# A change to a kernel

A Trainium2 kernel in Tile for eight cores. Each change is traced through the code before it is run; then its result is given, and at the end why.

## The inputs

From the reference program:

~~~python
D_MODEL = 1024
BATCH = 1
SEQ = 256
DEPTH = 2
N_MIXERS = 2
HEAD_DIM = 64
MIX_WIDTH = D_MODEL
MEM_HEADS = 4
MEM_WIDTH = MEM_HEADS * HEAD_DIM
TOK_WIDTH = MIX_WIDTH - MEM_WIDTH
MEM_LEN = 256
S5_GROUP_CH = 16
S5_GROUPS = TOK_WIDTH // S5_GROUP_CH
S5_STATE = 64
DT_MIN = 0.001
DT_MAX = 0.1
MOBA_HEADS = TOK_WIDTH // HEAD_DIM
MOBA_BLOCK = 256
MOBA_TOPK = 3
Q_CHUNK = 32
FFN_HIDDEN = -(-(8 * D_MODEL) // (3 * 256)) * 256
N_S5_LAYERS = (DEPTH + 1) // 2
N_MOBA_LAYERS = DEPTH // 2
RMS_EPS = 1e-6
NEG_INF = -1e30
kernel_name = "hybrid_s5_moba_memory_trunk"
~~~

The reference program's inputs, by name, type and shape, before any split over the cores:

~~~text
x: bfloat16 [1, 256, 1024]
mem: bfloat16 [1, 256, 1024]
mem_norm_g: bfloat16 [1024]
w_mem_kv: bfloat16 [1024, 512]
mix_norm_g: bfloat16 [2, 1024]
s5_w_in: bfloat16 [1, 1024, 1024]
s5_lambda_re: bfloat16 [1, 48, 64]
s5_lambda_im: bfloat16 [1, 48, 64]
s5_log_dt: bfloat16 [1, 48]
s5_b_re: bfloat16 [1, 48, 64, 16]
s5_b_im: bfloat16 [1, 48, 64, 16]
s5_c_re: bfloat16 [1, 48, 16, 64]
s5_c_im: bfloat16 [1, 48, 16, 64]
s5_d: bfloat16 [1, 768]
s5_w_glu: bfloat16 [1, 768, 768]
s5_b_glu: bfloat16 [1, 768]
moba_w_in: bfloat16 [1, 1024, 2560]
w_out: bfloat16 [2, 1024, 1024]
ffn_norm_g: bfloat16 [2, 1024]
w_gate: bfloat16 [2, 1024, 2816]
w_up: bfloat16 [2, 1024, 2816]
w_down: bfloat16 [2, 2816, 1024]
final_norm_g: bfloat16 [1024]
~~~

## The kernel

This version passes the check below. Parts that the changes do not touch are left out, as marked.

~~~python
import numpy as np
import concourse.bass as bass
import concourse.tile as tile
from concourse import mybir
from concourse.masks import make_identity
BF = mybir.dt.bfloat16
F16 = mybir.dt.float16
F32 = mybir.dt.float32
ALU = mybir.AluOpType
ACTF = mybir.ActivationFunctionType
AX = mybir.AxisListType
ET = mybir.EngineType
ALL = ("core_a", "core_b", "hbm")
GROUPS = [list(range(8))]
EPS = 1e-6
MAGIC = 12582912.0
TWO_PI = 6.283185307179586
HT = ((0, 128), (128, 128), (256, 96))
def input_shard_spec():
    return {
        "mem": (None, ALL, None),
        "s5_lambda_re": (None, ALL, None),
# ... lines 23 to 34 left out
        "w_up": (None, None, ALL),
        "w_down": (None, ALL, None),
    }
def _core_table():
    slopes = 2.0 ** (-8.0 * (np.arange(12) + 1) / 12)
    t = np.zeros((8, 202), np.float32)
    for c in range(8):
        h0 = c + c // 2
        t[c, 0:2] = slopes[h0:h0 + 2]
        t[c, 2 + c] = 1.0
        na = 64 if c % 2 == 0 else 32
        t[c, 10:10 + na] = 1.0
        t[c, 106 + na:202] = 1.0
    return t
def _lane_table():
    p = np.arange(128)
    tok = 4 * (p % 32) + p // 32
    t = np.zeros((128, 32 + 128 + 256), np.float32)
    t[p, p % 16] = 1.0
    t[:, 32:160] = (p[:, None] % 32) == (p[None, :] % 32)
    d = tok[:, None] - tok[None, :]
    t[:, 160:288] = 128 + d
    t[:, 288:416] = np.where(d >= 0, d, 1e30)
    return t
def kernel(tc, ins, outs):
    nc = tc.nc
    V, A, P, T, S = nc.vector, nc.scalar, nc.gpsimd, nc.tensor, nc.sync
    out = outs[0]
    core_tab = nc.inline_tensor(_core_table(), name="core_tab")
    lane_tab = nc.inline_tensor(_lane_table(), name="lane_tab")
    x = ins["x"][0]
    mem = ins["mem"][0]
    def after(dma, ins_):
        if ins_ is not None:
            tc.add_manual_dep(dma.ins, ins_.ins.name, mybir.DependencyInfo(mybir.DependencyClass.Sync, mybir.DependencyReason.DATA), reason="load pacing")
        return dma
    with (
        tc.sbuf_pool(name="wts", bufs=1) as wp,
        tc.sbuf_pool(name="act", bufs=1) as sp,
        tc.sbuf_pool(name="rot", bufs=2) as rp,
        tc.psum_pool(name="ps", bufs=1) as pp,
    ):
        def sb(shape, dt, name):
            return sp.tile(shape, dt, name=name)
        def rot(shape, dt, tag, bufs=2):
            return rp.tile(shape, dt, name=tag, tag=tag, bufs=bufs)
        def ps_mm(shape, name, dt=F32):
            return pp.tile(shape, dt, name=name, tag="mm", bufs=4)
        def ps_tp(shape, name, dt=BF):
            return pp.tile(shape, dt, name=name, tag="tp", bufs=2)
        jk = pp.tile([128, 512], F32, name="jk", tag="jk", bufs=1)
        fill = wp.tile([128, 512], BF, name="fill")
        V.memset(fill[:], 0.0)
        def busy(n):
            for _ in range(n):
                T.matmul(jk[:], fill[:, 0:128], fill[:], start=True, stop=True)
        def ps_sm(shape, name, dt=F32):
            return pp.tile(shape, dt, name=name, tag="sm", bufs=1)
        def kcols(w, start, n):
            return w.rearrange("(k p) n -> p k n", p=128)[:, :, bass.ds(start, n)]
# ... lines 95 to 102 left out
        bglu = sb([96, 1], BF, "bglu")
        gfr = sb([4, 256], BF, "gfr")
        win = wp.tile([128, 8, 160], BF, name="win")
        wkv = wp.tile([128, 8, 96], BF, name="wkv")
        wglu = wp.tile([96, 8, 96], BF, name="wglu")
        wo = [wp.tile([128, 8, 128], BF, name=f"wo{l}") for l in range(2)]
        wgu = [wp.tile([128, 8, 2, 352], BF, name=f"wgu{l}") for l in range(2)]
        wd = [wp.tile([128, 3, 1024], BF, name=f"wd{l}") for l in range(2)]
        ctab = wp.tile([128, 202], F32, name="ctab")
        lane = wp.tile([128, 416], F32, name="lane")
        wmo = wp.tile([128, 8, 416], BF, name="wmo")
        gfin = wp.tile([128, 256], F32, name="gfin")
        S.dma_start(out=xm[32:64, :], in_=mem)
        A.dma_start(out=ldt[:], in_=ins["s5_log_dt"][0].rearrange("(a b) -> b a", b=2))
        A.dma_start(out=prow[0:3, :], in_=ins["s5_lambda_re"][0].rearrange("(a b) p -> a (b p)", b=2))
        A.dma_start(out=prow[3:6, :], in_=ins["s5_lambda_im"][0].rearrange("(a b) p -> a (b p)", b=2))
        A.dma_start(out=grow[0:16, :], in_=ins["mix_norm_g"].rearrange("l (k p) -> (l k) p", p=128))
        pid = nc.sync.partition_id()
        S.dma_start(out=xm[0:32, :], in_=x.rearrange("(h c j) n -> h j c n", h=2, j=4)[bass.ds(pid // 4, 1), bass.ds(pid % 4, 1)].rearrange("a b c n -> (a b c) n"))
        warm = sb([128, 1], F32, "warm")
        V.memset(warm[:], 0.0)
        A.activation(warm[:], warm[:], ACTF.Exp)
        for ri, sfx in enumerate(("re", "im")):
            S.dma_start(out=bc[:, ri], in_=ins["s5_b_" + sfx][0].rearrange("(a b) p c -> (b p) a c", b=2))
        S.dma_start(out=grow[16:24, :], in_=ins["mem_norm_g"].rearrange("(k p) -> k p", p=128))
        S.dma_start(out=grow[24:26, :], in_=ins["ffn_norm_g"][:, :])
        for ri, sfx in enumerate(("re", "im")):
            S.dma_start(out=cc[:, ri, 0, :], in_=ins["s5_c_" + sfx][0].rearrange("g c p -> (g c) p"))
        S.dma_start(out=d_t[:], in_=ins["s5_d"][0].rearrange("(a q) -> q a", a=3))
        S.dma_start(out=win[:, :, 0:96], in_=kcols(ins["s5_w_in"][0], pid * 96, 96))
        S.dma_start(out=ctab[:], in_=core_tab[bass.ds(pid, 1), :].to_broadcast([128, 202]))
        tail = []
        def paced(dep, out_, in_):
            d = S.dma_start(out=out_, in_=in_)
            after(d, dep)
            if len(tail) >= 6:
                after(d, tail[-6])
            tail.append(d)
        def load_mem(dep):
            paced(dep, win[:, :, 96:160], kcols(ins["s5_w_in"][0], (pid // 2) * 64 + 768, 64))
            paced(dep, wkv[:, :, 0:64], kcols(ins["w_mem_kv"], (pid // 2) * 64, 64))
            paced(dep, wkv[:, :, 64:96], kcols(ins["w_mem_kv"], pid * 32 + 256, 32))
            paced(dep, bglu[:], ins["s5_b_glu"].rearrange("o n -> n o"))
            paced(dep, wglu[:], ins["s5_w_glu"][0].rearrange("(k p) n -> p k n", p=96))
            for h in range(2):
                paced(dep, xo[:, h, :], x[128 * h:128 * h + 128, bass.ds(pid * 128, 128)].rearrange("(c j) n -> j c n", j=4))
        def load_wo(dep, l):
            paced(dep, wo[l][0:96, 0:4], ins["w_out"][l, 0:384].rearrange("(k p) n -> p k n", p=96))
            paced(dep, wo[l][0:96, 4:8], ins["w_out"][l, 384:768].rearrange("(k p) n -> p k n", p=96))
            paced(dep, wo[l][96:128], ins["w_out"][l, 768:1024].rearrange("(k p) n -> p k n", p=32))
        def load_gu(dep, l, i):
            for q in range(4):
                paced(dep, wgu[l][:, 2 * q:2 * q + 2, i, :], ins[("w_gate", "w_up")[i]][l].rearrange("(k p) n -> p k n", p=128)[:, 2 * q:2 * q + 2, :])
        def load_wd(dep, l):
            for j in range(2):
                paced(dep, wd[l][:, j, :], ins["w_down"][l, 128 * j:128 * j + 128, :])
            paced(dep, wd[l][0:96, 2, :], ins["w_down"][l, 256:352, :])
        def load_tabs(dep):
            paced(dep, lane[:], lane_tab[:, :])
            paced(dep, gfr[:], ins["final_norm_g"].rearrange("(q n) -> q n", q=4))
        mw = ins["moba_w_in"][0]
        def load_mo(dep):
            for o, n, st in ((0, 128, (pid + pid // 2) * 64), (128, 128, (pid + pid // 2) * 64 + 768),
                             (256, 96, pid * 96 + 1536), (352, 64, (pid // 2) * 64 + 2304)):
                for q in range(2):
                    paced(dep, wmo[:, 4 * q:4 * q + 4, o:o + n], kcols(mw, st, n)[:, 4 * q:4 * q + 4, :])
        ident = wp.tile([128, 128], BF, name="ident")
        make_identity(nc, ident[:])
        ntab = wp.tile([128, 73], F32, name="ntab")
# ... lines 172 to 174 left out
        gm = wp.tile([128, 2], F32, name="gm")
# ... lines 176 to 178 left out
        ones1 = wp.tile([128, 1], BF, name="ones1")
        V.memset(ones1[:], 1.0)
        mhalf = wp.tile([128, 2], F32, name="mhalf")
        V.memset(mhalf[:], -0.5)
        p1 = sb([128, 2, 3, 65], BF, "p1")
        p2 = sb([128, 2, 3, 65], BF, "p2")
        V.memset(p1[:, :, :, 0:1], 0.0)
        V.memset(p2[:, :, :, 0:1], 0.0)
        cfa = [sb([128, 3, 8, 32], BF, f"cfa{ri}") for ri in range(2)]
        for ri in range(2):
            V.memset(cfa[ri][:, :, 0:3, :], 0.0)
        sel2 = wp.tile([2, 128], BF, name="sel2")
        V.tensor_copy(sel2[:].rearrange("p (b q) -> p b q", b=2), ident[0:2, 0:2].unsqueeze(2).to_broadcast([2, 2, 64]))
        sel4 = wp.tile([4, 128], BF, name="sel4")
        V.tensor_copy(sel4[:].rearrange("p (b q) -> p b q", b=4), ident[0:4, 0:4].unsqueeze(2).to_broadcast([4, 4, 32]))
        identh = wp.tile([128, 128], F16, name="identh")
        V.tensor_copy(identh[:], ident[:])
        nident = wp.tile([128, 128], F16, name="nident")
        V.tensor_scalar_mul(nident[:], ident[:], -1.0)
        identf = wp.tile([128, 128], F32, name="identf")
        V.tensor_copy(identf[:], ident[:])
        rep32 = wp.tile([32, 4, 32], BF, name="rep32")
        V.tensor_copy(rep32[:], ident[0:32, 0:32].unsqueeze(1).to_broadcast([32, 4, 32]))
        ag_h = [sb([128, 8, 256], F16, f"ag_h{i}") for i in range(2)]
        ag_y = [sb([96, 8, 128], F16, f"ag_y{h}") for h in range(2)]
        ag_m = [[sb([128, 8, 128], F16, f"ag_m{l}{h}") for h in range(2)] for l in range(2)]
        ag_x = [[sb([128, 8, 128], F16, f"ag_x{l}{h}") for h in range(2)] for l in range(3)]
        ag_s = [[sb([128, 8, 1], F32, f"ag_s{l}{h}") for h in range(2)] for l in range(3)]
        rs_0 = [sb([128, 8, 128], F16, f"rs_0{h}") for h in range(2)]
        rs_1 = [sb([128, 1024], F16, f"rs_1{h}") for h in range(2)]
        ag_o = [sb([128, 8, 256], BF, f"ag_o{h}") for h in range(2)]
        recvs = ag_h + ag_y + ag_m[0] + ag_m[1] + ag_x[0] + ag_x[1] + ag_x[2] + ag_s[0] + ag_s[1] + ag_s[2] + rs_0 + rs_1 + ag_o
        with (
            tc.collective(replica_groups=GROUPS, shared_outs=[t[:] for t in recvs], sems=len(recvs)) as cc_,
            tc.manual_schedule(engines={ET.PE, ET.Activation, ET.DVE, ET.Pool}),
        ):
            sem_of = {id(t): s for t, s in zip(recvs, cc_.sems)}
            def gather(dst, src):
                s = sem_of[id(dst)]
                inc = cc_.remote_dma_broadcast_einops(dst[:], src, remote_sem=s, repeat="R p f -> S p R f")
                cc_.wait_inc(s, inc, acquire=[dst[:]])
            def alltoall(dst, src, pat, **kw):
                s = sem_of[id(dst)]
                inc = cc_.remote_dma_broadcast_einops(dst[:], src, remote_sem=s, rearrange=pat, **kw)
                cc_.wait_inc(s, inc, acquire=[dst[:]])
            def rstd_from(ss, r):
                t = rot([128, 1], F32, "rstd_t", 4)
                V.tensor_scalar(t[:], ss, 1.0 / 1024, EPS, ALU.mult, ALU.add)
                P.tensor_tensor(r, t[:], mhalf[:, 0:1], op=ALU.pow)
            rT = ps_sm([128, 6], "rT", BF)
            dps = ps_mm([128, 3], "dps")
            T.matmul(dps[:], sel2[:], ldt[:], start=True, stop=True)
            T.transpose(rT[:], prow[:], ident[0:6, 0:6])
            dt = sb([128, 3], F32, "dt")
            A.activation(dt[:], dps[:], ACTF.Exp)
            lam = sb([128, 2, 3], F32, "lam")
            V.tensor_copy(lam[:].rearrange("p a b -> p (a b)"), rT[:])
            ld = sb([128, 2, 3], F32, "ld")
            V.tensor_tensor(ld[:], lam[:], dt[:].unsqueeze(1).to_broadcast([128, 2, 3]), op=ALU.mult)
            ssx = sb([64, 1], F32, "ssx")
            junk = sb([64, 1024], BF, "junk")
            A.activation(junk[:], xm[:], ACTF.Square, accum_out=ssx[:])
            mag = sb([128, 3, 9], F32, "mag")
            V.tensor_tensor(mag[:], ld[:, 0, :].unsqueeze(2).to_broadcast([128, 3, 9]),
                            ntab[:, 0:9].unsqueeze(1).to_broadcast([128, 3, 9]), op=ALU.mult)
            A.activation(mag[:].rearrange("p a b -> p (a b)"), mag[:].rearrange("p a b -> p (a b)"), ACTF.Exp)
            thf = sb([128, 3], F32, "thf")
            V.tensor_scalar_mul(thf[:], ld[:, 1, :], 1.0 / TWO_PI)
            f2 = lambda t: t.rearrange("p a b c -> p (a b c)")
            def phase_steps(n0, n, nm):
                ph = sb([128, 2, 3, n], F32, nm)
                phr = sb([128, 2, 3, n], F32, nm + "_r")
                return ph, [
                    lambda: V.tensor_tensor(ph[:, 1], thf[:].unsqueeze(2).to_broadcast([128, 3, n]),
                                            ntab[:, n0:n0 + n].unsqueeze(1).to_broadcast([128, 3, n]), op=ALU.mult),
                    lambda: V.tensor_scalar_add(ph[:, 0], ph[:, 1], 0.25),
                    lambda: V.tensor_scalar(f2(phr[:]), f2(ph[:]), MAGIC, MAGIC, ALU.add, ALU.subtract),
                    lambda: V.tensor_tensor(f2(ph[:]), f2(ph[:]), f2(phr[:]), op=ALU.subtract),
                ]
# ... lines 258 to 294 left out
            def make_w1p(key):
                ar, br = pairs[key]
                w1p[key] = sb([128, 3, 4, 32], F16, "w1p_" + key)
                V.tensor_tensor(
                    w1p[key][:], pw[:, ar, :, 0:4].unsqueeze(3).to_broadcast([128, 3, 4, 32]),
                    bd[:, br].unsqueeze(2).to_broadcast([128, 3, 4, 32]), op=ALU.mult)
            V.tensor_copy(cc[:, :, 1, :], cc[:, :, 0, :])
            cps = ps_tp([128, 2, 96], "cps")
            for ri in range(2):
                T.transpose(cps[:, ri], cc[:, ri].rearrange("p d q -> p (d q)"), ident[0:96, 0:96])
            dcol_ps = ps_sm([128, 3], "dcol_ps")
            T.matmul(dcol_ps[:], rep32[:].rearrange("p a b -> p (a b)"), d_t[:], start=True, stop=True)
            busy(3)
            make_w1p("rr")
            dx = V.tensor_tensor(xT[0][:], tpx[:, :, 0:32], gx[:, 0:8].unsqueeze(2).to_broadcast([128, 8, 32]), op=ALU.mult)
            load_mem(dx)
            load_wo(dx, 0)
            load_tabs(dx)
            load_gu(dx, 0, 0)
            make_w1p("ii")
            cd = sb([128, 2, 3, 32], BF, "cd")
            V.tensor_tensor(cd[:].rearrange("p r a (g c) -> p (r a) g c", g=2),
                            cps[:].rearrange("p r (a g c) -> p (r a) g c", g=2, a=3),
                            gm[:].unsqueeze(1).unsqueeze(3).to_broadcast([128, 6, 2, 16]), op=ALU.mult)
            make_w1p("ri")
            make_w1p("ir")
# ... lines 321 to 348 left out
            def make_w1(ri):
                a, b, idn = (("rr", "ii", nident), ("ri", "ir", identh))[ri]
                wps = ps_mm([128, 3, 128], f"w1ps{ri}")
                for q in range(3):
                    T.matmul(wps[:, q], w1p[a][:, q].rearrange("p j c -> p (j c)"), identh[:], start=True, stop=False)
                    T.matmul(wps[:, q], w1p[b][:, q].rearrange("p j c -> p (j c)"), idn[:], start=False, stop=True)
                A.copy(w1[ri][:].rearrange("p a n -> p (a n)"), wps[:].rearrange("p a n -> p (a n)"))
# ... lines 356 to 359 left out
            def hx(i, k, a, b):
                return ag_h[i][:, a:b, 32 * k:32 * k + 32]
            U = sb([128, 3, 2, 32], F16, "U")
# ... lines 363 to 376 left out
            def make_cw(key, eng):
                qr, cr = {"ii": (1, 1), "rr": (0, 0), "ri": (0, 1), "ir": (1, 0)}[key]
                cw[key] = sb([128, 3, 5, 32], F32, "cw_" + key)
                eng.tensor_tensor(cw[key][:], (qn if qr == cr else qneg)[:, qr].unsqueeze(3).to_broadcast([128, 3, 5, 32]),
                                  cd[:, cr].unsqueeze(2).to_broadcast([128, 3, 5, 32]), op=ALU.mult)
# ... lines 382 to 441 left out
            def emit_y(h):
# ... lines 443 to 445 left out
                for i in range(4):
                    for si, st in enumerate(steps):
                        for q in range(3):
# ... lines 449 to 452 left out
                            else:
                                wi, src, part = st
                                T.matmul(o, cfa[wi][:, q, 4 + i, :], src[:, part, q, ks],
                                         start=False, stop=(si == 5), tile_position=(0, 32 * q))
                A.activation(y_own[h][:], y[0:96, :], ACTF.Gelu)
                gather(ag_y[h], y_own[h][:])
            emit_y(0)
            emit_y(1)
            def mem_scores(qm, tag):
                s = ps_mm([128, 256], "ms_" + tag)
                for i in range(2):
                    T.matmul(s[:, 128 * i:128 * i + 128], qm, km[:, 128 * i:128 * i + 128], start=True, stop=True)
                return s
            ms0 = [mem_scores(qm0[:, 128 * h:128 * h + 128], f"l0{h}") for h in range(2)]
            busy(1)
            exp_warm = sb([96, 1], F32, "exp_warm")
            A.activation(exp_warm[:], y_own[1][:, 0:1], ACTF.Exp, scale=0.0)
            place = sb([128, 8, 128], BF, "place")
            P.tensor_tensor(place[:], ident[:].unsqueeze(1).to_broadcast([128, 8, 128]), ctab[:, 2:10].unsqueeze(2).to_broadcast([128, 8, 128]), op=ALU.mult)
            def softmax_T(s_in, nk, bias, scale, tag, ev):
                pr = rot([128, 256], F16, "pr_" + tag)
                rs = rot([128, 1], F32, "rs_" + tag)
                A.activation(pr[:, 0:nk], s_in, ACTF.Exp, bias=bias, scale=scale, accum_out=rs[:])
                V.reciprocal(rs[:], rs[:])
                V.tensor_scalar_mul(pr[:, 0:nk], pr[:, 0:nk], rs[:])
                return pr
            def flip(pr, nk, tag, ev):
                n = nk // 128
                tp = ps_tp([128, 2, 128], "tp_" + tag, F16)
                for k in range(n):
                    T.transpose(tp[:, k, :], pr[:, 128 * k:128 * k + 128], identh[:])
                pT = rot([128, 2, 128], F16, "pT_" + tag)
                (A.copy if ev is A else ev.tensor_copy)(pT[:, 0:n].rearrange("p a q -> p (a q)"), tp[:, 0:n].rearrange("p a q -> p (a q)"))
                return pT
            def row_max(s):
                nmax = rot([128, 1], F32, "mmax")
                V.reduce_max(nmax[:], s[:], axis=AX.X, negate=True)
                return nmax
            mix = [[sb([128, 128], F16, f"mix{l}{h}") for h in range(2)] for l in range(2)]
            nmax0 = [row_max(ms0[h]) for h in range(2)]
            for h in range(2):
                z = ps_mm([96, 128], f"z{h}")
                for k in range(8):
                    d = T.matmul(z[:], wglu[:, k, :], ag_y[h][:, k, :], start=(k == 0), stop=(k == 7))
                if h == 1:
                    load_gu(d, 0, 1)
                prm = softmax_T(ms0[h][:], 256, nmax0[h][:], 1.0, "m", V)
                V.tensor_scalar_mul(yh[h][:], y_own[h][:], 0.5)
                th = rot([96, 128], F32, "th")
                A.activation(th[:], z[:], ACTF.Tanh, bias=bh[:], scale=0.5)
                pT = flip(prm, 256, "m", V)
                mo = ps_mm([128, 128], f"mo{h}")
                for k in range(2):
                    T.matmul(mo[96:128, :], vm[:, k, :], pT[:, k, :], start=(k == 0), stop=(k == 1), tile_position=(0, 96))
                d = V.scalar_tensor_tensor(mix[0][h][0:96, :], th[:], 1.0, yh[h][:], ALU.add, ALU.mult)
                A.copy(mix[0][h][96:128, :], mo[96:128, :])
                gather(ag_m[0][h], mix[0][h][:])
            load_wd(d, 0)
            busy(3)
            j8 = sb([128, 8], F32, "j8")
            V.tensor_tensor_reduce(j8[:], gx[:, 8:16], ctab[:, 2:10], 1.0, 0.0, ALU.mult, ALU.add, gx[:, 26:27])
            alibi = []
            for a in range(2):
                it = sb([128, 256], F32, f"alibi{a}")
                V.tensor_scalar(it[:], lane[:, 160:416], ctab[:, a:a + 1], -8.0, ALU.mult, ALU.mult)
                alibi.append(it)
            selb = sb([128, 32], F16, "selb")
            V.tensor_copy(selb[:], lane[:, 0:32])
            gps = ps_mm([128, 256], "gps")
            T.matmul(gps[:], sel4[:], gfr[:], start=True, stop=True)
            V.tensor_copy(gfin[:], gps[:])
            hi = [[sb([128, 128], F16, f"hi{l}{h}") for h in range(2)] for l in range(3)]
            def out_proj(l, h, terms):
                acc = ps_mm([128, 128], f"x1_{l}{h}")
                for i, (lhs, rhs) in enumerate(terms):
                    T.matmul(acc[:], lhs, rhs, start=(i == 0), stop=False)
                for k in range(8):
                    T.matmul(acc[:], wo[l][:, k, :], ag_m[l][h][:, k, :], start=False, stop=(k == 7))
                return acc
            def share_a(acc, g, dst):
                snd = rot([128, 128], F16, "snd", 4)
                A.mul(snd[:], acc[:], g)
                gather(dst, snd[:])
            def share_b(acc, l, h):
                sq = rot([128, 128], BF, "sq")
                A.activation(sq[:], acc[:], ACTF.Square)
                A.copy(hi[l][h][:], acc[:])
                ssp = ps_sm([128, 1], f"ssp{l}{h}")
                T.matmul(ssp[:], sq[:], ones1[:], start=True, stop=True)
                ssc = rot([128, 1], F32, "ssc", 4)
                V.tensor_copy(ssc[:], ssp[:])
                gather(ag_s[l][h], ssc[:])
            def share_x(acc, g, dst, l, h):
                share_a(acc, g, dst)
                share_b(acc, l, h)
            def xk(src, k):
                return src[:, k, :]
            def norm_of(src):
                ss = rot([128, 1], F32, "ss", 3)
                V.tensor_reduce(ss[:], src[:].rearrange("p r o -> p (r o)"), axis=AX.X, op=ALU.add)
                r = rot([128, 1], F32, "rcol", 3)
                rstd_from(ss[:], r[:])
                return r
            first = {}
            def gate_mm(l, h, src):
                gt = ps_mm([128, 352], f"gt{l}{h}")
                for k in range(8):
                    d = T.matmul(gt[:], xk(src, k), wgu[l][:, k, 0, :], start=(k == 0), stop=(k == 7))
                    if k == 0:
                        first[f"gt{l}{h}"] = d
                return gt
            def gate_up(l, h, src, ssrc, gt=None):
                gt = gate_mm(l, h, src) if gt is None else gt
                ups_ = []
                for o, n in ((0, 256), (256, 96)):
                    up = ps_mm([128, 256], f"up{l}{h}{o}")
                    for k in range(8):
                        T.matmul(up[:, 0:n], xk(src, k), wgu[l][:, k, 1, o:o + n], start=(k == 0), stop=(k == 7))
                    ups_.append(up)
                def fin():
                    r = norm_of(ssrc)
                    r2 = rot([128, 2], F32, "r2", 3)
                    V.tensor_scalar_mul(r2[:, 0:1], r[:], 0.5)
                    V.tensor_tensor(r2[:, 1:2], r2[:, 0:1], r[:], op=ALU.mult)
                    th = rot([128, 352], F32, "thg")
                    A.activation(th[:], gt[:], ACTF.Tanh, scale=r2[:, 0:1])
                    ga = rot([128, 352], F32, "ga")
                    hid = rot([128, 352], F16, "hid")
                    V.scalar_tensor_tensor(ga[:], th[:], 1.0, gt[:], ALU.add, ALU.mult)
                    for up, o, n in ((ups_[0], 0, 256), (ups_[1], 256, 96)):
                        V.scalar_tensor_tensor(hid[:, o:o + n], up[:, 0:n], r2[:, 1:2], ga[:, o:o + n], ALU.mult, ALU.mult)
                    return hid
                return fin
            def hid_T(hid):
                hT = rot([128, 3, 128], F16, "hT")
                tp = ps_tp([128, 2, 128], "tp_hid", F16)
                for j in range(2):
                    T.transpose(tp[:, j, :], hid[:, 128 * j:128 * j + 128], identh[:])
                A.copy(hT[:, 0:2].rearrange("p a q -> p (a q)"), tp[:].rearrange("p a q -> p (a q)"))
                tp2 = ps_tp([96, 128], "tp_hid2", F16)
                T.transpose(tp2[:], hid[:, 256:352], identh[:])
                V.tensor_copy(hT[0:96, 2], tp2[:])
                return hT
            def down(l, h, hT, extra=None):
                part = rot([128, 1024], F16, "part")
                for c in range(4):
                    dn = ps_mm([128, 256], f"do{l}{h}{c}")
                    for j, (o, n) in enumerate(HT):
                        first[f"do{l}{h}"] = T.matmul(dn[:], hT[0:n, j], wd[l][0:n, j, 256 * c:256 * c + 256], start=(j == 0), stop=(j == 2 and extra is None))
                    if extra is not None:
                        T.matmul(dn[:], extra, place[:, 2 * c:2 * c + 2].rearrange("p a q -> p (a q)"), start=False, stop=True)
                    if c % 2 == 0:
                        A.copy(part[:, 256 * c:256 * c + 256], dn[:])
                    else:
                        d = V.tensor_copy(part[:, 256 * c:256 * c + 256], dn[:])
                return part, d
            for h in range(2):
                share_x(out_proj(0, h, [(xo[:, h, :], ident[:])]), gx[:, 24:25], ag_x[0][h], 0, h)
            def send_0(h, hid):
                part, _ = down(0, h, hid_T(hid))
                alltoall(rs_0[h], part[:].rearrange("p (r f) -> p r f", r=8), "R p S f -> S p R f")
            def sum_0(h):
                acc = ps_mm([128, 128], f"x2_{h}")
                T.matmul(acc[:], identh[:], hi[0][h][:], start=True, stop=False)
                for k in range(8):
                    T.matmul(acc[:], rs_0[h][:, k, :], identh[:], start=False, stop=(k == 7))
                return acc
            def share_2(h, acc):
                share_x(acc, gx[:, 26:27], ag_x[1][h], 1, h)
            busy(3)
            fin = gate_up(0, 0, ag_x[0][0], ag_s[0][0])
            gt1 = gate_mm(0, 1, ag_x[0][1])
            load_mo(first["gt00"])
            send_0(0, fin())
            fin = gate_up(0, 1, ag_x[0][1], ag_s[0][1], gt1)
            hid = fin()
            acc = sum_0(0)
            share_2(0, acc)
            send_0(1, hid)
            load_wo(first["do01"], 1)
            load_gu(first["do01"], 1, 0)
            busy(3)
            qkT = [sb([128, 2, 128], F16, f"qkT{h}") for h in range(2)]
            va = [sb([128, 2, 96], F16, f"va{h}") for h in range(2)]
            def att_proj(h, mid=None, mid2=None):
                src = ag_x[1][h]
                pj = ps_mm([128, 416], f"pj{h}")
                for k in range(8):
                    T.matmul(pj[:], xk(src, k), wmo[:, k, :], start=(k == 0), stop=(k == 7))
# ... lines 642 to 650 left out
                if mid is not None:
                    mid2(acc)
                tqk = ps_tp([128, 2, 128], f"tqk{h}", F16)
                T.transpose(tqk[:, 0], qk[:, 0:128], identh[:])
                T.transpose(tqk[:, 1], qk[:, 128:256], identh[:])
                tqm = ps_sm([64, 128], f"tqm{h}")
                T.transpose(tqm[:], qm[:], identf[:])
                V.tensor_copy(qkT[h][:], tqk[:])
                qmT = rot([64, 128], F32, "qmT")
                A.mul(qmT[:], tqm[:], 0.125)
                V.scalar_tensor_tensor(va[h][:], pj[:, 256:352].unsqueeze(1).to_broadcast([128, 2, 96]), r[:],
                                       ctab[:, 10:202].rearrange("p (a n) -> p a n", a=2), ALU.mult, ALU.mult)
                if mid is not None:
                    share_b(acc, 1, 1)
                return qmT
            def att_scores(h, qmT):
                s_ = [ps_mm([128, 256], f"s{h}{a}") for a in range(2)]
                for i in range(h + 1):
                    for a in range(2):
                        first[f"s{h}"] = T.matmul(s_[a][:, 128 * i:128 * i + 128], qkT[h][64 * a:64 * a + 64, 0], qkT[i][64 * a:64 * a + 64, 1], start=True, stop=True)
                return s_, mem_scores(qmT[:], f"l1{h}")
            def att_soft(h, s_, sm, mid=None):
                nk = 128 * (h + 1)
                den = rot([128, 3], F32, "den3")
                prs = []
                for a in range(2):
                    sbs = rot([128, 256], F32, "sbs")
                    mn = rot([128, 1], F32, "mn")
                    pr = rot([128, 256], F16, f"pr_h{a}")
                    V.tensor_tensor_reduce(sbs[:, 0:nk], s_[a][:, 0:nk], alibi[a][:, 256 - nk:256], -0.125, 3e38, ALU.add, ALU.min, mn[:])
                    A.activation(pr[:, 0:nk], sbs[:, 0:nk], ACTF.Exp, bias=mn[:], scale=-1.0, accum_out=den[:, a:a + 1])
                    prs.append(pr)
                    if a == 0 and mid is not None:
                        mid()
# ... lines 685 to 691 left out
                V.reciprocal(den[:, 2:3], den[:, 2:3])
                V.tensor_scalar_mul(prm[:], prm[:], den[:, 2:3])
                return prs, prm
            def att_out(h, prs, prm):
                n = h + 1
                tp = ps_tp([128, 2, n, 128], f"tph{h}", F16)
                for a in range(2):
                    for i in range(n):
                        T.transpose(tp[:, a, i], prs[a][:, 128 * i:128 * i + 128], identh[:])
                pT = rot([128, 2, n, 128], F16, f"pTh{h}", 1)
                A.copy(pT[:].rearrange("p a i q -> p (a i q)"), tp[:].rearrange("p a i q -> p (a i q)"))
                tpm = ps_tp([128, 2, 128], f"tpm{h}", F16)
                for i in range(2):
                    T.transpose(tpm[:, i], prm[:, 128 * i:128 * i + 128], identh[:])
                pTm = rot([128, 2, 128], F16, "pT_m")
                V.tensor_copy(pTm[:], tpm[:])
                ao = ps_mm([128, 128], f"ao{h}")
                for a in range(2):
                    for i in range(n):
                        T.matmul(ao[0:96, :], va[i][:, a, :], pT[:, a, i], start=(a + i == 0), stop=(a == 1 and i == h))
                for k in range(2):
                    T.matmul(ao[96:128, :], vm[:, k, :], pTm[:, k, :], start=(k == 0), stop=(k == 1), tile_position=(0, 96))
                V.tensor_copy(mix[1][h][:], ao[:])
                gather(ag_m[1][h], mix[1][h][:])
            def share_1(h):
                share_x(out_proj(1, h, [(identh[:], hi[1][h][:])]), gx[:, 25:26], ag_x[2][h], 2, h)
            qmT0 = att_proj(0, lambda: sum_0(1), lambda acc: share_a(acc, gx[:, 26:27], ag_x[1][1]))
            sc0 = att_scores(0, qmT0)
            load_gu(first["s0"], 1, 1)
            busy(3)
            pr0 = att_soft(0, *sc0)
            att_out(0, *pr0)
            busy(1)
            qmT1 = att_proj(1)
            sc1 = att_scores(1, qmT1)
            load_wd(first["s1"], 1)
            acc = out_proj(1, 0, [(identh[:], hi[1][0][:])])
            busy(2)
            pr1 = att_soft(1, *sc1, mid=lambda: share_a(acc, gx[:, 25:26], ag_x[2][0]))
            share_b(acc, 2, 0)
            att_out(1, *pr1)
            busy(1)
            def last_a(h, hid):
                part, _ = down(1, h, hid_T(hid), hi[2][h][:])
                alltoall(rs_1[h], part[:], "R (S a) f -> S (R a) f", sizes={"a": 16})
            def last_b(h):
                x3 = ps_mm([128, 256], f"x3_{h}")
                for q in range(4):
                    T.matmul(x3[32 * q:32 * q + 32, :], selb[:], rs_1[h][:, 256 * q:256 * q + 256], start=True, stop=True, tile_position=(0, 32 * q))
                sq = rot([128, 256], BF, "sq3")
                s3 = rot([128, 1], F32, "s3")
                A.activation(sq[:], x3[:], ACTF.Square, accum_out=s3[:])
                xg = rot([128, 256], F32, "xg")
                V.tensor_tensor(xg[:], x3[:], gfin[:], op=ALU.mult)
                tot = ps_sm([128, 1], f"tot{h}")
                T.matmul(tot[:], lane[:, 32:160], s3[:], start=True, stop=True)
                r = rot([128, 1], F32, "rfin")
                rstd_from(tot[:], r[:])
                fo = rot([128, 256], BF, "fo")
                V.tensor_scalar_mul(fo[:], xg[:], r[:])
                gather(ag_o[h], fo[:])
                for q in range(4):
                    dst = out[0, 128 * h:128 * h + 128, 256 * q:256 * q + 256].rearrange("(r a j) f -> a j r f", r=2, j=4)
                    (S if q % 2 or h == 0 else A).dma_start(out=dst, in_=ag_o[h][32 * q:32 * q + 16].rearrange("a (j r) f -> a j r f", j=4))
            fin = gate_up(1, 0, ag_x[2][0], ag_s[2][0])
            hid = fin()
            share_1(1)
            last_a(0, hid)
            busy(2)
            fin = gate_up(1, 1, ag_x[2][1], ag_s[2][1])
            hid = fin()
            last_a(1, hid)
            last_b(0)
            busy(8)
            last_b(1)
~~~

## The check

Each version is built for the chip and then run in the instruction-level simulator with its race detector on. The run must end, and the outputs must be finite and agree with the reference within bounds. A version can fail by a data race, a semaphore race, a deadlock, NaN or inf, wrong values, a read of memory that it has not written, or a refusal by the build. The simulator fills memory that was never written with NaN and refuses most reads of bytes that still belong to an earlier tile. Tile gives a tile its slot at its first write; tiles of one tag take their slots in the order in which the code first writes them, while other ready work may be reordered; a deadlock over slots is found when the kernel is built.

## Change 1, to the kernel above

~~~diff
--- before.py
+++ after.py
@@ -49,9 +49,10 @@
 def _lane_table():
     p = np.arange(128)
     tok = 4 * (p % 32) + p // 32
-    t = np.zeros((128, 32 + 128 + 256), np.float32)
+    t = np.zeros((128, 64 + 96 + 256), np.float32)
     t[p, p % 16] = 1.0
-    t[:, 32:160] = (p[:, None] % 32) == (p[None, :] % 32)
+    t[p, 48 + p % 16] = 1.0
+    t[:, 64:128] = (p[:, None] % 16) == (p[None, :64] % 16)
     d = tok[:, None] - tok[None, :]
     t[:, 160:288] = 128 + d
     t[:, 288:416] = np.where(d >= 0, d, 1e30)
@@ -111,7 +112,7 @@
         ctab = wp.tile([128, 202], F32, name="ctab")
         lane = wp.tile([128, 416], F32, name="lane")
         wmo = wp.tile([128, 8, 416], BF, name="wmo")
-        gfin = wp.tile([128, 256], F32, name="gfin")
+        gfin = wp.tile([64, 256], F32, name="gfin")
         S.dma_start(out=xm[32:64, :], in_=mem)
         A.dma_start(out=ldt[:], in_=ins["s5_log_dt"][0].rearrange("(a b) -> b a", b=2))
         A.dma_start(out=prow[0:3, :], in_=ins["s5_lambda_re"][0].rearrange("(a b) p -> a (b p)", b=2))
@@ -189,8 +190,8 @@
             V.memset(cfa[ri][:, :, 0:3, :], 0.0)
         sel2 = wp.tile([2, 128], BF, name="sel2")
         V.tensor_copy(sel2[:].rearrange("p (b q) -> p b q", b=2), ident[0:2, 0:2].unsqueeze(2).to_broadcast([2, 2, 64]))
-        sel4 = wp.tile([4, 128], BF, name="sel4")
-        V.tensor_copy(sel4[:].rearrange("p (b q) -> p b q", b=4), ident[0:4, 0:4].unsqueeze(2).to_broadcast([4, 4, 32]))
+        sel4 = wp.tile([4, 64], BF, name="sel4")
+        V.tensor_copy(sel4[:].rearrange("p (b q) -> p b q", b=4), ident[0:4, 0:4].unsqueeze(2).to_broadcast([4, 4, 16]))
         identh = wp.tile([128, 128], F16, name="identh")
         V.tensor_copy(identh[:], ident[:])
         nident = wp.tile([128, 128], F16, name="nident")
@@ -206,7 +207,7 @@
         ag_s = [[sb([128, 8, 1], F32, f"ag_s{l}{h}") for h in range(2)] for l in range(3)]
         rs_0 = [sb([128, 8, 128], F16, f"rs_0{h}") for h in range(2)]
         rs_1 = [sb([128, 1024], F16, f"rs_1{h}") for h in range(2)]
-        ag_o = [sb([128, 8, 256], BF, f"ag_o{h}") for h in range(2)]
+        ag_o = [sb([64, 8, 256], BF, f"ag_o{h}") for h in range(2)]
         recvs = ag_h + ag_y + ag_m[0] + ag_m[1] + ag_x[0] + ag_x[1] + ag_x[2] + ag_s[0] + ag_s[1] + ag_s[2] + rs_0 + rs_1 + ag_o
         with (
             tc.collective(replica_groups=GROUPS, shared_outs=[t[:] for t in recvs], sems=len(recvs)) as cc_,
@@ -233,6 +234,8 @@
             A.activation(dt[:], dps[:], ACTF.Exp)
             lam = sb([128, 2, 3], F32, "lam")
             V.tensor_copy(lam[:].rearrange("p a b -> p (a b)"), rT[:])
+            for q in range(2):
+                P.dma_start(out=wgu[0][:, 4 * q:4 * q + 4, 0, :], in_=ins["w_gate"][0].rearrange("(k p) n -> p k n", p=128)[:, 4 * q:4 * q + 4, :])
             ld = sb([128, 2, 3], F32, "ld")
             V.tensor_tensor(ld[:], lam[:], dt[:].unsqueeze(1).to_broadcast([128, 2, 3]), op=ALU.mult)
             ssx = sb([64, 1], F32, "ssx")
@@ -310,7 +313,8 @@
             load_mem(dx)
             load_wo(dx, 0)
             load_tabs(dx)
-            load_gu(dx, 0, 0)
+            load_gu(dx, 0, 1)
+            load_wd(dx, 0)
             make_w1p("ii")
             cd = sb([128, 2, 3, 32], BF, "cd")
             V.tensor_tensor(cd[:].rearrange("p r a (g c) -> p (r a) g c", g=2),
@@ -469,13 +473,6 @@
             A.activation(exp_warm[:], y_own[1][:, 0:1], ACTF.Exp, scale=0.0)
             place = sb([128, 8, 128], BF, "place")
             P.tensor_tensor(place[:], ident[:].unsqueeze(1).to_broadcast([128, 8, 128]), ctab[:, 2:10].unsqueeze(2).to_broadcast([128, 8, 128]), op=ALU.mult)
-            def softmax_T(s_in, nk, bias, scale, tag, ev):
-                pr = rot([128, 256], F16, "pr_" + tag)
-                rs = rot([128, 1], F32, "rs_" + tag)
-                A.activation(pr[:, 0:nk], s_in, ACTF.Exp, bias=bias, scale=scale, accum_out=rs[:])
-                V.reciprocal(rs[:], rs[:])
-                V.tensor_scalar_mul(pr[:, 0:nk], pr[:, 0:nk], rs[:])
-                return pr
             def flip(pr, nk, tag, ev):
                 n = nk // 128
                 tp = ps_tp([128, 2, 128], "tp_" + tag, F16)
@@ -490,13 +487,18 @@
                 return nmax
             mix = [[sb([128, 128], F16, f"mix{l}{h}") for h in range(2)] for l in range(2)]
             nmax0 = [row_max(ms0[h]) for h in range(2)]
+            prm0, rs0 = [], []
+            for h in range(2):
+                prm0.append(rot([128, 256], F16, "pr_m"))
+                rs0.append(rot([128, 1], F32, "rs_m"))
+                A.activation(prm0[h][:], ms0[h][:], ACTF.Exp, bias=nmax0[h][:], accum_out=rs0[h][:])
             for h in range(2):
                 z = ps_mm([96, 128], f"z{h}")
                 for k in range(8):
                     d = T.matmul(z[:], wglu[:, k, :], ag_y[h][:, k, :], start=(k == 0), stop=(k == 7))
-                if h == 1:
-                    load_gu(d, 0, 1)
-                prm = softmax_T(ms0[h][:], 256, nmax0[h][:], 1.0, "m", V)
+                prm = prm0[h]
+                V.reciprocal(rs0[h][:], rs0[h][:])
+                V.tensor_scalar_mul(prm[:], prm[:], rs0[h][:])
                 V.tensor_scalar_mul(yh[h][:], y_own[h][:], 0.5)
                 th = rot([96, 128], F32, "th")
                 A.activation(th[:], z[:], ACTF.Tanh, bias=bh[:], scale=0.5)
@@ -507,8 +509,7 @@
                 d = V.scalar_tensor_tensor(mix[0][h][0:96, :], th[:], 1.0, yh[h][:], ALU.add, ALU.mult)
                 A.copy(mix[0][h][96:128, :], mo[96:128, :])
                 gather(ag_m[0][h], mix[0][h][:])
-            load_wd(d, 0)
-            busy(3)
+            busy(1)
             j8 = sb([128, 8], F32, "j8")
             V.tensor_tensor_reduce(j8[:], gx[:, 8:16], ctab[:, 2:10], 1.0, 0.0, ALU.mult, ALU.add, gx[:, 26:27])
             alibi = []
@@ -516,11 +517,8 @@
                 it = sb([128, 256], F32, f"alibi{a}")
                 V.tensor_scalar(it[:], lane[:, 160:416], ctab[:, a:a + 1], -8.0, ALU.mult, ALU.mult)
                 alibi.append(it)
-            selb = sb([128, 32], F16, "selb")
-            V.tensor_copy(selb[:], lane[:, 0:32])
-            gps = ps_mm([128, 256], "gps")
-            T.matmul(gps[:], sel4[:], gfr[:], start=True, stop=True)
-            V.tensor_copy(gfin[:], gps[:])
+            selb = sb([128, 64], F16, "selb")
+            V.tensor_copy(selb[:], lane[:, 0:64])
             hi = [[sb([128, 128], F16, f"hi{l}{h}") for h in range(2)] for l in range(3)]
             def out_proj(l, h, terms):
                 acc = ps_mm([128, 128], f"x1_{l}{h}")
@@ -538,6 +536,7 @@
                 A.activation(sq[:], acc[:], ACTF.Square)
                 A.copy(hi[l][h][:], acc[:])
                 ssp = ps_sm([128, 1], f"ssp{l}{h}")
+                busy(3)
                 T.matmul(ssp[:], sq[:], ones1[:], start=True, stop=True)
                 ssc = rot([128, 1], F32, "ssc", 4)
                 V.tensor_copy(ssc[:], ssp[:])
@@ -592,6 +591,7 @@
                 tp2 = ps_tp([96, 128], "tp_hid2", F16)
                 T.transpose(tp2[:], hid[:, 256:352], identh[:])
                 V.tensor_copy(hT[0:96, 2], tp2[:])
+                busy(2)
                 return hT
             def down(l, h, hT, extra=None):
                 part = rot([128, 1024], F16, "part")
@@ -613,6 +613,7 @@
                 alltoall(rs_0[h], part[:].rearrange("p (r f) -> p r f", r=8), "R p S f -> S p R f")
             def sum_0(h):
                 acc = ps_mm([128, 128], f"x2_{h}")
+                busy(2)
                 T.matmul(acc[:], identh[:], hi[0][h][:], start=True, stop=False)
                 for k in range(8):
                     T.matmul(acc[:], rs_0[h][:, k, :], identh[:], start=False, stop=(k == 7))
@@ -622,6 +623,9 @@
             busy(3)
             fin = gate_up(0, 0, ag_x[0][0], ag_s[0][0])
             gt1 = gate_mm(0, 1, ag_x[0][1])
+            gps = ps_mm([64, 256], "gps")
+            T.matmul(gps[:], sel4[:], gfr[:], start=True, stop=True)
+            V.tensor_copy(gfin[:], gps[:])
             load_mo(first["gt00"])
             send_0(0, fin())
             fin = gate_up(0, 1, ag_x[0][1], ag_s[0][1], gt1)
@@ -664,6 +668,7 @@
                     share_b(acc, 1, 1)
                 return qmT
             def att_scores(h, qmT):
+                busy(1)
                 s_ = [ps_mm([128, 256], f"s{h}{a}") for a in range(2)]
                 for i in range(h + 1):
                     for a in range(2):
@@ -705,6 +710,7 @@
                     T.transpose(tpm[:, i], prm[:, 128 * i:128 * i + 128], identh[:])
                 pTm = rot([128, 2, 128], F16, "pT_m")
                 V.tensor_copy(pTm[:], tpm[:])
+                busy(2)
                 ao = ps_mm([128, 128], f"ao{h}")
                 for a in range(2):
                     for i in range(n):
@@ -735,24 +741,30 @@
                 part, _ = down(1, h, hid_T(hid), hi[2][h][:])
                 alltoall(rs_1[h], part[:], "R (S a) f -> S (R a) f", sizes={"a": 16})
             def last_b(h):
-                x3 = ps_mm([128, 256], f"x3_{h}")
-                for q in range(4):
-                    T.matmul(x3[32 * q:32 * q + 32, :], selb[:], rs_1[h][:, 256 * q:256 * q + 256], start=True, stop=True, tile_position=(0, 32 * q))
-                sq = rot([128, 256], BF, "sq3")
-                s3 = rot([128, 1], F32, "s3")
+                x3 = ps_mm([64, 256], f"x3_{h}")
+                for b in range(2):
+                    for q in range(2):
+                        c = 2 * q + b
+                        T.matmul(x3[32 * q:32 * q + 32, :], selb[:, 32 * b:32 * b + 32], rs_1[h][:, 256 * c:256 * c + 256],
+                                 start=(b == 0), stop=(b == 1), tile_position=(0, 32 * q))
+                sq = rot([64, 256], BF, "sq3")
+                s3 = rot([64, 1], F32, "s3")
                 A.activation(sq[:], x3[:], ACTF.Square, accum_out=s3[:])
-                xg = rot([128, 256], F32, "xg")
+                xg = rot([64, 256], F32, "xg")
                 V.tensor_tensor(xg[:], x3[:], gfin[:], op=ALU.mult)
-                tot = ps_sm([128, 1], f"tot{h}")
-                T.matmul(tot[:], lane[:, 32:160], s3[:], start=True, stop=True)
-                r = rot([128, 1], F32, "rfin")
-                rstd_from(tot[:], r[:])
-                fo = rot([128, 256], BF, "fo")
+                tot = ps_sm([64, 1], f"tot{h}")
+                T.matmul(tot[:], lane[0:64, 64:128], s3[:], start=True, stop=True)
+                t = rot([64, 1], F32, "tfin")
+                r = rot([64, 1], F32, "rfin")
+                V.tensor_scalar(t[:], tot[:], 1.0 / 1024, EPS, ALU.mult, ALU.add)
+                P.tensor_tensor(r[:], t[:], mhalf[0:64, 0:1], op=ALU.pow)
+                fo = rot([64, 256], BF, "fo")
                 V.tensor_scalar_mul(fo[:], xg[:], r[:])
                 gather(ag_o[h], fo[:])
-                for q in range(4):
-                    dst = out[0, 128 * h:128 * h + 128, 256 * q:256 * q + 256].rearrange("(r a j) f -> a j r f", r=2, j=4)
-                    (S if q % 2 or h == 0 else A).dma_start(out=dst, in_=ag_o[h][32 * q:32 * q + 16].rearrange("a (j r) f -> a j r f", j=4))
+                for i in range(2):
+                    dst = out[0, 128 * h + 64 * i:128 * h + 64 * i + 64, :].rearrange("(a j) (q f) -> q a j f", j=4, q=4)
+                    src = ag_o[h][:].rearrange("p (j r) f -> p j r f", r=2)[:, :, i, :].rearrange("(q a) j f -> q a j f", q=4)
+                    (A if i and h else S).dma_start(out=dst, in_=src)
             fin = gate_up(1, 0, ag_x[2][0], ag_s[2][0])
             hid = fin()
             share_1(1)
~~~

### Trace

1. Hunks in order.
 - `_lane_table`: width 64 + 96 + 256 = 416, as before; ones at columns `p % 16` and `48 + p % 16`; a mod-16 mask in 64:128.
 - `gfin` becomes [64, 256], `sel4` [4, 64], and `ag_o` [64, 8, 256].
 - Two `P.dma_start` loads of `wgu[0][:, 4*q:4*q+4, 0, :]` follow the `lam` copy.
 - After `load_tabs(dx)` come `load_gu(dx, 0, 1)` and `load_wd(dx, 0)`; their later calls go.
 - `softmax_T` goes; `prm0`, `rs0` (tags `pr_m`, `rs_m`) hold the two Exps, now ahead of the `z` loop.
 - `selb` becomes [128, 64]. The `gps` block leaves the setup after the mix loop.
 - `busy` calls are added or altered in `share_b`, `hid_T`, `sum_0`, `att_scores`, `att_out` and after the mix loop (bank `jk`).
 - `gps` (tag `mm`) and the `gfin` copy return after `gt1 = gate_mm(...)`.
 - `last_b` works on 64 partitions; two output DMAs per half replace four.

2. Does the new lane layout damage the alibi? `V.tensor_scalar(it[:], lane[:, 160:416], ...)` reads columns 160:416. The writes at 160:288 and 288:416 are unchanged, and the new ones stop at column 127. `selb` takes 0:64, all inside the table. Closed by the column limits.

3. Does `last_b` place the sums properly? For b=0 the stationary slice `selb[:, 0:32]` has ones in columns 0 to 15 and zeros in 16 to 31. For b=1, slice 32:64 has zeros in its first 16 columns and ones in its last 16.
 With q=0, b=0, c=0, rows 0-15 receive chunk 0; q=0, b=1, c=1 adds chunk 1 to rows 16-31. With q=1, b=1, c=3, rows 48-63 receive chunk 3. Row 16c+a is therefore channel chunk c, matching `sel4`, whose blocks are 16 wide.
 Start flags: order (b0,q0), (b0,q1), (b1,q0), (b1,q1). Could the second start wipe the first group? The Trainium skill's page "PSUM — Partial Sum Buffer" states that a starting matmul clears written-bits over the bank times only the 32-partition quadrants that it writes. q=0 owns quadrant 0 and q=1 quadrant 1, so each start clears only its own.
 `tot` uses `lane[0:64, 64:128]` (K=64, M=64), summing the four rows with the same `p % 16`. The arithmetic stands.

4. Are the early weights written before reading? The gate half of `wgu[0]` is written by the two Pool loads, q=0 covering k 0-3 and q=1 covering k 4-7; `load_gu(dx, 0, 1)` covers the up half. `gate_mm(0, 0, ...)` reads all eight k later, through the same tile, which Tile tracks. `wd[0]` gets its three loads from `load_wd(dx, 0)`. All bytes that are read have a writer in earlier code.

5. Do the hoisted Exps hold too many slots? `ms0` holds two `mm` tiles; each Exp reads one after its `row_max`. Then `z0` and `mo0` make four at most, and both `ms0` tiles are released by Exps ahead of any `z` work on ScalarE. `pr_m` and `rs_m` have two buffers each for two tiles. No wait goes backwards here.

6. The added `busy` calls write `jk`, a tile of its own tag with one buffer and no printed reader. In `share_b` they precede the `ssp` matmul, which waits only for `sq`. They add PE time and hold no `mm` slot.

7. The moved `gps` takes an `mm` slot: `return pp.tile(shape, dt, name=name, tag="mm", bufs=4)`. Which `mm` tiles are live there?
 `fin = gate_up(0, 0, ...)` first writes `gt00`, then `up000` and `up00256`: three. `gt1 = gate_mm(0, 1, ...)` first writes `gt01`: four. Then `T.matmul(gps[:], sel4[:], gfr[:], ...)` is the first write of a fifth. The preceding `x1_00` and `x1_01` can have been released already, but that only lets the four named tiles in; it leaves no spare.

8. Can any of those four be released before `gps` is written? `gt00` is read by `A.activation(th[:], gt[:], ACTF.Tanh, scale=r2[:, 0:1])` and by `V.scalar_tensor_tensor(ga[:], ...)`. `up000` and `up00256` are read by the `hid` writes. All of these stand inside `fin()`, whose call is `send_0(0, fin())`, below the `gfin` copy. `gt01` is read in the next `fin()`, later still. No read of any of the four stands above `gps`.

9. Does the position of `fin()` matter, given that other ready work can be reordered? The body is under `tc.manual_schedule(engines={ET.PE, ET.Activation, ET.DVE, ET.Pool})`, which reads as leaving these four engines in written order. On VectorE the order is then `V.tensor_copy(gfin[:], gps[:])`, followed by `norm_of`'s `tensor_reduce`, the two `r2` writes, `ga` and `hid`. The Trainium skill's PSUM page gives the VectorE queue as strict FIFO, so nothing passes the waiting copy on the engine.
 The chain is: the `gfin` copy needs the `gps` matmul; that matmul needs an `mm` slot; the earliest slot needs `fin()`'s VectorE reads of `gt00` and the up tiles; those stand behind the `gfin` copy. ScalarE cannot break it, since the Tanh needs `r2` from VectorE, and a Tanh alone would not finish `gt00`.
 In the old place, `gps` was first written ahead of the gate tiles with its copy next to it. The cycle closes on one core and needs no timing; only reordering of VectorE against the written order would open it.

10. Remaining places. The output DMA's source is `rearrange("(q a) j f -> q a j f", q=4)` over `ag_o`, so its second dimension steps whole partitions. The skill's DMA page warns that an SBUF-side pattern stepping partitions in a non-leading dimension mis-addresses. Indices otherwise agree: core R = 2j + r, token 64i + 4a + j. Whether the lowering folds or splits q and a is not visible, so this is a possible later fault, reachable only at the end of the run.
 `att_proj`, `att_soft`, `emit_y` and `input_shard_spec` are partly left out and are not judged.

11. Weighing: the four-slot cycle at `gps` comes first, since it is met when slots are assigned, and it holds under the written order of the manual schedule. The output pattern would be reached only afterwards. The forecast is a deadlock over `mm` slots, found while building. The doubt left is whether the scheduler could hoist `fin()`'s work over the `gfin` copy.

Verdict before the run: it deadlocks (chance of passing: 9 in 100).

### Result

The version deadlocked.

~~~text
concourse.bass_interp.DeadlockException: Deadlock detected!
Tile gps_926 (needed by I-927, InstMatmult from kernel.py::627) is waiting for a slot of tag 'mm' of pool 'ps' (bufs=4); all of that tag's slots are held by gt00_890, gt01_917, up000_899, up00256_908.
If the tiles on a line above must be live at the same time, raise bufs= for their tag or give some of them another tag.
Core 0, ins I-928, InstTensorCopy from kernel.py::628 deadlocked waiting for instruction I-927, InstMatmult from kernel.py::627 to complete in instruction I-928
Core 0, ins I-938, InstTensorReduce from kernel.py::551 deadlocked waiting for instruction I-928, InstTensorCopy from kernel.py::628 to start in instruction I-938
Core 0, ins I-941, InstTensorScalarPtr from kernel.py::227 deadlocked waiting for instruction I-938, InstTensorReduce from kernel.py::551 to complete in instruction I-941
Core 0, ins I-942, InstTensorTensor from kernel.py::228 deadlocked waiting for instruction I-941, InstTensorScalarPtr from kernel.py::227 to complete in instruction I-942
Core 0, ins I-944, InstTensorScalarPtr from kernel.py::574 deadlocked waiting for instruction I-942, InstTensorTensor from kernel.py::228 to complete in instruction I-944
Core 0, ins I-944, InstTensorScalarPtr from kernel.py::574 deadlocked waiting for instruction I-941, InstTensorScalarPtr from kernel.py::227 to start in instruction I-944
Core 0, ins I-945, InstTensorTensor from kernel.py::575 deadlocked waiting for instruction I-942, InstTensorTensor from kernel.py::228 to complete in instruction I-945
Core 0, ins I-945, InstTensorTensor from kernel.py::575 deadlocked waiting for instruction I-944, InstTensorScalarPtr from kernel.py::574 to complete in instruction I-945
Core 0, ins I-947, InstActivation from kernel.py::577 deadlocked waiting for instruction I-944, InstTensorScalarPtr from kernel.py::574 to complete in instruction I-947
Core 0, ins I-950, InstTensorScalarPtr from kernels/tile_
~~~

## Trying a fix

Steps 7 to 9 found this. I-927 is the `gps` matmul; gt00, gt01, up000 and up00256 hold all four `mm` slots. I-928 is the `gfin` copy, and I-938, the reduce in `norm_of`, waits behind it. Writing `gps` after `send_0(0, fin())` lets three slots go first.

~~~diff
--- before.py
+++ after.py
@@ -624,9 +624,9 @@
             fin = gate_up(0, 0, ag_x[0][0], ag_s[0][0])
             gt1 = gate_mm(0, 1, ag_x[0][1])
+            load_mo(first["gt00"])
+            send_0(0, fin())
             gps = ps_mm([64, 256], "gps")
             T.matmul(gps[:], sel4[:], gfr[:], start=True, stop=True)
             V.tensor_copy(gfin[:], gps[:])
-            load_mo(first["gt00"])
-            send_0(0, fin())
             fin = gate_up(0, 1, ag_x[0][1], ag_s[0][1], gt1)
             hid = fin()
~~~

After `fin()` only `gt01` stays held; the four `down` tiles pass through the other three slots, each with its copy written before `gps`. The `gfin` copy frees the slot before the next two up tiles need it, and no slot is added. The main doubt is one that the deadlock hid: the output DMA's source steps partitions in its second dimension, which may be refused or give wrong values. Left-out lines add a little. Chance of passing: 74 in 100.

The patched version read memory that it had not written, or went out of bounds.

~~~text
concourse.bass_interp.WorkerFailure: Worker process crashed during simulation: 5 (exit code 1), 6 (exit code 1), 7 (exit code 1)
Worker 5 raised ValueError: ag_o0_213: access pattern [[32768, 4], [512, 64], [1, 256]] at element offset 0, with 2-byte elements, spans bytes [0, 65024) of each partition, counted from the tensor's first byte there, but the tensor's bytes there are [0, 4096). On trn2 a run past the end does not wrap into the next partition: it lands on whatever is allocated after the tensor in the same one. Keep the access inside the tensor, or allocate one tensor that covers the whole range
(The other workers' errors are in this exception's `raised`, and on stderr.)
~~~

### A second try, on top of the first

The first fault is gone: the run is past the build and the slot wait, and step 10's doubt now shows. Worker 5 names `ag_o0`, a [64, 8, 256] tile whose partition row has 2048 elements, 4096 bytes. In [[32768, 4], [512, 64], [1, 256]] the 4 is q, stepping 16 rows; the 64 is a (16, step 2048) folded with j (4, step 512). Only dim 0 chooses partitions, so the folded dim runs on inside one: 63 * 512 + 256 = 32512 elements, 65024 bytes. Offset 0 is i = 0; i = 1 and `ag_o1` come from the same line. The other workers' errors are not printed. The source must lead with the 16 partitions of one q. Four transfers per half, in the earlier version's form with blocks of 16, supply that.

~~~diff
--- before.py
+++ after.py
@@ -762,8 +762,7 @@
                 V.tensor_scalar_mul(fo[:], xg[:], r[:])
                 gather(ag_o[h], fo[:])
-                for i in range(2):
-                    dst = out[0, 128 * h + 64 * i:128 * h + 64 * i + 64, :].rearrange("(a j) (q f) -> q a j f", j=4, q=4)
-                    src = ag_o[h][:].rearrange("p (j r) f -> p j r f", r=2)[:, :, i, :].rearrange("(q a) j f -> q a j f", q=4)
-                    (A if i and h else S).dma_start(out=dst, in_=src)
+                for q in range(4):
+                    dst = out[0, 128 * h:128 * h + 128, 256 * q:256 * q + 256].rearrange("(r a j) f -> a j r f", r=2, j=4)
+                    (S if q % 2 or h == 0 else A).dma_start(out=dst, in_=ag_o[h][16 * q:16 * q + 16].rearrange("a (j r) f -> a j r f", j=4))
             fin = gate_up(1, 0, ag_x[2][0], ag_s[2][0])
             hid = fin()
~~~

Each source now starts at partition 16q, leads with 16 partitions and stays inside the 4096-byte row. The pattern is that of the version that passed, only with blocks 16 apart instead of 32. Core 2j + r still maps to token 64r + 4a + j and block q to columns 256q on, so all outputs are written once. What remains is the 64-row sum itself, which no run has yet confirmed, and left-out lines. Chance of passing: 88 in 100.

The patched version passed the check.

The last run confirms both repairs together under the check; it was not run on a chip. The patch cures both faults and gives up two output DMAs per half for the earlier four. "The source must lead with the 16 partitions of one q" is stricter than the rule, which asks only that the partitions come from the leading dimension. The first try's "before the next two up tiles need it" is false too: with `gt01` and `gps` those two make four, so they do not need the slot of `gps`. The `gps` lines could also stand above `fin = gate_up(0, 0, ag_x[0][0], ag_s[0][0])`.

## Why change 1 failed

The rule for the slots comes from the first message and the written order: a tile's first write waits for a slot, and, where `tc.manual_schedule` keeps an engine in written order, the reads that would free one may not stand behind that tile's own reader on that engine. Before the change `gps` was written ahead of `out_proj`, with its copy right after it.

The rule for the second fault is on the Trainium skill's page "DMA: Bandwidth & Descriptors": on the SBUF side the partition comes from dim 0 alone, and a later step stays inside that partition's row. Before the change each source took one block of partitions as its leading dimension.

On a chip. The build stops while the instructions are being ordered, so no program exists and nothing reaches a chip.

The trace in hindsight. The forecast was right, by the right cause. Steps 7 to 9 decided it, and the message's wait for the `gfin` copy to start settles the doubt about hoisting `fin()`. Step 9's reading of `tc.manual_schedule` was a guess that this confirms for VectorE.

Step 6 is false where it says that the `ssp` matmul "waits only for `sq`". It also reads `ones1`, and its tile has tag `sm` with `bufs=1`, so it waits for the previous `sm` tile's release. This does not bear on either fault.

Step 10's suspicion of the source split into `q a j f` was right. The run after the first try reached it: q stayed the leading dimension and a was folded with j, so nothing but q chose partitions. The patched version takes the partitions of each source from the leading dimension and passed. Step 11 placed the two faults in the right order.

To carry over. When a change moves the first write of a PSUM tile below other tiles of its tag, count the live tiles against `bufs` at the new place, and check that the reads that free them neither stand behind the moved tile's first write or reader in an engine's written order nor depend on work that does. When it merges DMAs, check that the SBUF side still takes its partitions from the leading dimension alone.
